# A change to a kernel

A Trainium2 kernel in Tile. Each change is traced through the code before it is run; then its result is given, and at the end why.

## The inputs

From the reference program:

~~~python
D_MODEL = 1024
BATCH = 1
SEQ = 512
DEPTH = 1
PLE_DIM = 256
NORM_EPS = 1e-6
DA_HEADS = 4
DA_HEAD_DIM = 64
DA_V_DIM = 2 * DA_HEAD_DIM
DA_QK = DA_HEADS * 2 * DA_HEAD_DIM
DA_WIDTH = DA_HEADS * DA_V_DIM
DA_IN_WIDTH = 2 * DA_QK + DA_WIDTH
ROPE_THETA = 500000.0
ROT_DIM = DA_HEAD_DIM // 4
Q_BLOCK = 128
RW_HEAD = 64
RW_WIDTH = D_MODEL - DA_WIDTH
RW_HEADS = RW_WIDTH // RW_HEAD
DECAY_LORA = 64
AAA_LORA = 64
GATE_LORA = 128
RW_IN_WIDTH = 3 * RW_WIDTH + DECAY_LORA + AAA_LORA + GATE_LORA
RW_GN_EPS = 64e-5
IN_WIDTH = DA_IN_WIDTH + RW_IN_WIDTH
PEER_HEADS = 8
N_KEYS = 128
N_EXPERTS = N_KEYS * N_KEYS
PEER_TOPK = 16
PEER_QDIM = 256
PEER_HALF = PEER_QDIM // 2
TOKEN_BLOCK = 128
kernel_name = "hymba_diffattn_rwkv7_peer_block"
~~~

The reference program's inputs, by name, type and shape:

~~~text
x: float32 [1, 512, 1024]
p: float32 [1, 1, 512, 256]
positions: int32 [1, 512]
norm_mix_g: float32 [1, 1024]
w_in: float32 [1, 1024, 3328]
lam_q1: float32 [1, 64]
lam_k1: float32 [1, 64]
lam_q2: float32 [1, 64]
lam_k2: float32 [1, 64]
da_subln_g: float32 [1, 128]
rw_mu: float32 [1, 1792]
rw_w0: float32 [1, 512]
rw_w_up: float32 [1, 64, 512]
rw_a0: float32 [1, 512]
rw_a_up: float32 [1, 64, 512]
rw_g_up: float32 [1, 128, 512]
rw_k_k: float32 [1, 512]
rw_k_a: float32 [1, 512]
rw_r_k: float32 [1, 8, 64]
rw_ln_g: float32 [1, 512]
rw_ln_b: float32 [1, 512]
w_out: float32 [1, 1024, 1024]
norm_ffn_g: float32 [1, 1024]
peer_w_q: float32 [1, 1024, 2048]
peer_sub_keys: float32 [1, 8, 2, 128, 128]
peer_u: float32 [1, 16384, 1024]
peer_v: float32 [1, 16384, 1024]
norm_ple_g: float32 [1, 1024]
ple_gate_w: float32 [1, 1024, 1024]
ple_proj_w: float32 [1, 256, 1024]
norm_final_g: float32 [1024]
~~~

## The kernel

This version passes the check below. Parts that the changes do not touch are left out, as marked.

~~~python
import math
from contextlib import ExitStack
import numpy as np
import concourse.bass as bass
import concourse.tile as tile
from concourse import mybir
F32 = mybir.dt.float32
F32R = mybir.dt.float32r
F16 = mybir.dt.float16
I32 = mybir.dt.int32
U32 = mybir.dt.uint32
AF = mybir.ActivationFunctionType
OP = mybir.AluOpType
AX = mybir.AxisListType
PSUM = bass.MemoryType.PSUM
T = 512
D = 1024
NB = 4
# ... lines 19 to 37 left out
def bcast_row(ap, n):
    return bass.AP(tensor=ap.tensor, offset=ap.offset, ap=[[0, 128], [1, n]])
def by_row(ap):
    return bass.AP(tensor=ap.tensor, offset=ap.offset, ap=[[512, 4], [2048, 32], [1, 512]])
class Kernel:
# ... lines 43 to 46 left out
    def debug(self, name, src, dst=None):
        if name in self.dbg:
            self.nc.sync.dma_start(self.a[name] if dst is None else dst, src)
# ... lines 50 to 58 left out
    def pool(self, ctx, name, bufs=1, **kw):
        if kw.get("space") != bass.MemoryType.DRAM:
            kw["reuse_waits"] = "tile"
        return ctx.enter_context(self.tc.tile_pool(name=name, bufs=bufs, **kw))
# ... lines 63 to 66 left out
    def rsqrt(self, pool, x, cols, name):
        nc = self.nc
        half = pool.tile([128, cols], F32, name=name + "h")
        nc.vector.tensor_scalar(half, x, -0.5, None, op0=OP.mult)
# ... lines 71 to 73 left out
        nc.vector.tensor_scalar(guess, bits, -1.0, float(0x5F3759DF), op0=OP.mult, op1=OP.add)
        y, t = guess.bitcast(F32), bits.bitcast(F32)
        for _ in range(3):
            nc.vector.tensor_tensor(t, y, half, op=OP.mult)
            nc.vector.tensor_tensor(t, t, y, op=OP.mult)
            nc.vector.scalar_tensor_tensor(y, t, 1.5, y, op0=OP.add, op1=OP.mult)
        return y
    def rstd(self, pool, ss, n, eps, cols=1, name="rs"):
        r = pool.tile([128, cols], F32, name=name + "m")
        self.nc.vector.tensor_scalar(r, ss, 1.0 / n, eps, op0=OP.mult, op1=OP.add)
        return self.rsqrt(pool, r, cols, name)
    def behind(self, i, first):
        self.tc.add_manual_dep(i.ins, first.ins.name, mybir.DependencyInfo(
            mybir.DependencyClass.NoSync, mybir.DependencyReason.DATA), reason="order")
    def squares(self, scr, h, ss):
        self.behind(self.nc.scalar.activation(scr, h, AF.Square, accum_out=ss), self.last_hi)
# ... lines 90 to 93 left out
    def split_later(self, hi, lo, src, eng=None, g=None):
        nc = self.nc
        eng = eng or nc.vector
        if g is not None and eng is nc.gpsimd:
            eng.tensor_scalar(src, src, g, None, op0=OP.mult)
            g = None
        self.last_hi = nc.scalar.activation(hi, src, AF.Copy, **({} if g is None else {"scale": g}))
        def rest():
            if g is None:
# ... lines 103 to 108 left out
    def transpose_split(self, psum, xn, hi, lo, t0=0, k_to=0, tag="tp"):
        nc = self.nc
        nk = xn.shape[1] // 128
        for k0 in range(0, nk, 4):
# ... lines 113 to 116 left out
            d = slice(k_to + k0, k_to + k0 + kn)
            self.split(hi[:, d, t0:t0 + 128], lo[:, d, t0:t0 + 128], ps[:, :kn, :])
    def fetch(self, src, pattern=None):
        raw = self.wp.tile([128, D], F32, name="wraw", tag="raw", bufs=3)
        n = 1
        for x in src.shape[1:]:
            n *= x
        self.nc.sync.dma_start(raw[:, :n] if len(src.shape) == 2 else
                               raw[:, :n].rearrange("p (k n) -> p k n", k=src.shape[1]), src)
        return raw[:, :n]
    def halves_of(self, n):
        whi = self.wp.tile([128, D], F32R, name="whi", tag="hi", bufs=2)
        wlo = self.wp.tile([128, D], F32R, name="wlo", tag="lo", bufs=2)
        return whi[:, :n], wlo[:, :n]
    def halves(self, raw, eng=None):
        whi, wlo = self.halves_of(raw.shape[1])
        self.split(whi, wlo, raw, eng)
        return whi, wlo
    def stream(self, w, c0, n, nk=KC, eng=None, g=None):
        for k in range(0, nk, 2):
            raw = self.fetch(w[k * 128:(k + 2) * 128, c0:c0 + n].rearrange("(k p) n -> p k n", k=2))
            if g is None:
                hi, lo = self.halves(raw, eng)
            else:
                hi, lo = self.halves_of(raw.shape[1])
            for j in range(2):
                s = slice(j * n, (j + 1) * n)
                if g is not None:
                    self.split(hi[:, s], lo[:, s], raw[:, s], eng, g[:, k + j:k + j + 1])
                yield k + j, hi[:, s], lo[:, s]
# ... lines 147 to 149 left out
    def proj_steps(self, psum, hi, lo, w, c0, n, consume, nk=KC, eng=None, g=None, among={}):
        nc = self.nc
        accs = [psum.tile([128, 512], F32, name=f"acc{b}", tag="acc", bufs=4) for b in range(NB)]
        for k, whi, wlo in self.stream(w, c0, n, nk, eng, g):
            for step in among.get(k, ()):
                step()
            for b in range(NB):
                s = slice(b * 128, b * 128 + 128)
# ... lines 158 to 161 left out
            if k < nk - 1:
                yield
        for b in range(NB):
            consume(b, accs[b][:, :n])
        yield
    def resident(self, pool, w, ks, eng=None, g=None):
        out = []
        for k in ks:
            raw = self.fetch(w[k * 128:(k + 1) * 128, :])
            if k < 2:
                hi, lo = self.halves_of(raw.shape[1])
# ... lines 173 to 175 left out
            self.split(hi, lo, raw, eng[k % len(eng)] if eng else None, None if g is None else g[:, k:k + 1])
            out.append((hi, lo))
        return out
    def proj_block(self, psum, hi, lo, w, consume, bufs=4):
        for e in range(2):
            self.proj_parts(psum, [(hi, lo, e)], w, [lambda ps: consume(e, ps)], bufs)
    def proj_parts(self, psum, parts, w, consumers, bufs=4):
        nc = self.nc
        outs = [psum.tile([128, 512], F32, name="accr", tag="acc", bufs=bufs) for _ in parts]
        for k, (whi, wlo) in enumerate(w):
            for o, (hi, lo, e) in zip(outs, parts):
                d = slice(512 * e, 512 * e + 512)
                hk, lk = (x[k // 4][:, k % 4] if isinstance(x, list) else x[:, k] for x in (hi, lo))
                nc.tensor.matmul(o, hk, whi[:, d], start=(k == 0), stop=False)
                nc.tensor.matmul(o, hk, wlo[:, d], start=False, stop=False)
                nc.tensor.matmul(o, lk, whi[:, d], start=False, stop=(k == len(w) - 1))
        for o, consume in zip(outs, consumers):
            consume(o)
    def mixer_consts(self, pool):
        nc, a = self.nc, self.a
        def same_chunk(t, keep_le=None):
            v = t.rearrange("p (c r) -> p c r", c=4)
            nc.gpsimd.affine_select(v, v, pattern=[[-32, 4], [0, 32]], base=0, channel_multiplier=1,
                                    compare_op=OP.is_ge, fill=0.0)
            nc.gpsimd.affine_select(v, v, pattern=[[32, 4], [0, 32]], base=31, channel_multiplier=-1,
                                    compare_op=OP.is_ge, fill=0.0)
            if keep_le == 0:
                nc.gpsimd.affine_select(t, t, pattern=[[1, 128]], base=0, channel_multiplier=-1,
                                        compare_op=OP.is_ge, fill=0.0)
            elif keep_le == 1:
                nc.gpsimd.affine_select(t, t, pattern=[[1, 128]], base=0, channel_multiplier=-1,
                                        compare_op=OP.is_gt, fill=0.0)
            elif keep_le == 2:
                nc.gpsimd.affine_select(t, t, pattern=[[-1, 128]], base=0, channel_multiplier=1,
                                        compare_op=OP.is_gt, fill=0.0)
        self.tri_le = pool.tile([128, 128], F32, name="tri_le")
        nc.gpsimd.memset(self.tri_le, -EXPH)
        same_chunk(self.tri_le, 0)
# ... lines 214 to 223 stand in the diff
                                compare_op=OP.is_ge, fill=0.0)
        nc.gpsimd.affine_select(self.chunk_ind, self.chunk_ind, pattern=[[32, 4]], base=31, channel_multiplier=-1,
                                compare_op=OP.is_ge, fill=0.0)
        causal = pool.tile([128, 128], F32, name="causal")
        nc.gpsimd.memset(causal, 0.0)
        nc.gpsimd.affine_select(causal, causal, pattern=[[-1, 128]], base=0, channel_multiplier=1,
                                compare_op=OP.is_ge, fill=MASK)
        self.causal = pool.tile([128, 128], F32R, name="causal_r")
        nc.gpsimd.tensor_copy(self.causal, causal)
        self.ident_r = pool.tile([128, 128], F32R, name="ident_r")
        nc.gpsimd.tensor_copy(self.ident_r, self.ident)
        self.w_up = pool.tile([65, 512], F32, name="w_up")
        nc.sync.dma_start(self.w_up[0:64, :], a["rw_w_up"])
        nc.sync.dma_start(self.w_up[64:65, :], a["rw_w0"])
        self.a_up = pool.tile([65, 512], F32, name="a_up")
        nc.sync.dma_start(self.a_up[0:64, :], a["rw_a_up"])
        nc.sync.dma_start(self.a_up[64:65, :], a["rw_a0"])
        self.k_k = self.load_bcast(pool, "rw_k_k", 512)
        self.k_a = self.load_bcast(pool, "rw_k_a", 512)
        self.r_k = self.load_bcast(pool, "rw_r_k", 512)
    def late_consts(self, pool):
        nc, a = self.nc, self.a
        self.g_up = pool.tile([128, 512], F32, name="g_up")
# ... lines 247 to 251 left out
    def lambdas(self, pool):
# ... lines 253 to 261 left out
        self.behind(nc.scalar.activation(e, e, AF.Exp), self.last_z)
        self.nlam = pool.tile([128, 1], F32, name="nlam")
        nc.vector.tensor_sub(self.nlam, e[:, 1:2], e[:, 0:1])
        nc.vector.tensor_scalar(self.nlam, self.nlam, -LAM_INIT, None, op0=OP.add)
    def rope_tables(self, pool, tmp):
# ... lines 267 to 277 left out
        nc.vector.tensor_tensor(ang, pf[:, :, None].to_broadcast([128, NB, 8]),
                                freq[:, None, :].to_broadcast([128, NB, 8]), op=OP.mult)
# ... lines 280 to 293 left out
        def reduce(y, name):
            q = f(name + "q")
            nc.vector.tensor_scalar(q, y, 1.0 / (2 * math.pi), MAGIC, op0=OP.mult, op1=OP.add)
            nc.vector.tensor_scalar(q, q, MAGIC, None, op0=OP.subtract)
            for c in P:
                nc.vector.scalar_tensor_tensor(y, q, -c, y, op0=OP.mult, op1=OP.add)
        def high(y, step, name):
            h = f(name)
            m = MAGIC * step
            nc.vector.tensor_scalar(h, y, m, None, op0=OP.add)
# ... lines 304 to 308 left out
        terms = []
        for step, nme in ((2.0 ** 20, "h2"), (2.0 ** 9, "h1")):
            h = high(x0, step, nme)
            c = parts(math.remainder(step, 2 * math.pi), 12)
            y = f(nme + "y")
            nc.vector.tensor_scalar(y, h, c[0] / step, None, op0=OP.mult)
            reduce(y, nme)
            for cc in c[1:]:
                nc.vector.scalar_tensor_tensor(y, h, cc / step, y, op0=OP.mult, op1=OP.add)
            terms.append(y)
        reduce(x0, "x0")
        for y in terms:
            nc.vector.tensor_add(x0, x0, y)
        reduce(x0, "xr")
        self.sin = pool.tile([128, NB, 8], F32, name="sin")
        self.cos = pool.tile([128, NB, 8], F32, name="cos")
        lim = 3.1415925
        nc.vector.tensor_scalar(x0, x0, lim, -lim, op0=OP.min, op1=OP.max)
        self.behind(nc.scalar.activation(self.sin.rearrange("p b j -> p (b j)"), x0, AF.Sin), self.last_z)
        w = f("xw")
        nc.vector.tensor_scalar(x0, x0, math.pi / 2, None, op0=OP.add)
        nc.vector.tensor_scalar(w, x0, math.pi, -2 * math.pi, op0=OP.is_gt, op1=OP.mult)
        nc.vector.tensor_add(x0, x0, w)
# ... lines 332 to 340 stand in the diff
        zt = {}
        mu = self.p2("mu")
        nc.sync.dma_start(mu[:, :n], bcast_row(self.a["rw_mu"][:, g0:g0 + n], n))
        def consume(b, ps):
            zt[b] = self.p2("z")
            self.last_z = nc.scalar.activation(zt[b][:, :n], ps, AF.Copy, scale=rs[:, b:b + 1])
            if b == NB - 1:
                for x in range(NB):
                    shift(x)
        def shift(b):
            z, zp = zt[b], self.p2("zp")
            nc.sync.dma_start(zp[1:113, :n], z[0:112, :n])
            nc.sync.dma_start(zp[113:128, :n], z[112:127, :n])
            if b == 0:
                nc.vector.memset(zp[0:1, :n], 0.0)
            else:
                nc.sync.dma_start(zp[0:1, :n], zt[b - 1][127:128, :n])
            nc.gpsimd.tensor_tensor(zp[:, :n], zp[:, :n], z[:, :n], op=OP.subtract)
            nc.gpsimd.tensor_tensor(zp[:, :n], zp[:, :n], mu[:, :n], op=OP.mult)
            o = alloc()
            nc.gpsimd.tensor_tensor(o, z[:, :n], zp[:, :n], op=OP.add)
            zs[b] = o
        return zs, consume
    def rw_keys(self, k):
        nc, sm, p2 = self.nc, self.small, self.p2
        kk = p2("kk")
        self.behind(nc.vector.tensor_mul(kk, k, self.k_k), self.last_lo)
        sq = p2("ksq")
        self.behind(nc.scalar.activation(sq, kk, AF.Square), self.last_hi)
        nr = sm.tile([128, 8], F32, name="knr")
        nc.vector.tensor_reduce(nr, sq.rearrange("p (h i) -> p h i", h=8), axis=AX.X, op=OP.add)
# ... lines 372 to 374 left out
        nc.vector.tensor_tensor(kk3, kk3, nr[:, :, None].to_broadcast([128, 8, 64]), op=OP.mult)
        return kk
    def rw_prepare(self, b, psum, r, k, v, kk, lx, st):
        nc = self.nc
        ident, sm, p2, p4 = self.ident, self.small, self.p2, self.p4
        st["v"] = v
        nc.sync.dma_start(by_row(self.d_v[b]), v)
        self.behind(nc.scalar.activation(lx[:, 0:64], lx[:, 0:64], AF.Tanh), self.mark)
        self.behind(nc.scalar.activation(lx[:, 128:256], lx[:, 128:256], AF.Sigmoid), self.mark)
# ... lines 384 to 390 left out
        st["lg"] = sm.tile([128, 128], F32, name="lg", bufs=NB)
        nc.vector.tensor_copy(st["lg"], pt[:, 2, :])
        p1 = psum.tile([128, 512], F32, name="plw", tag="mm")
        nc.tensor.matmul(p1, lw[:, 0, :], self.w_up, start=True, stop=True)
        sw = p2("sw")
        nc.scalar.activation(sw, p1, AF.Sigmoid)
        pa = psum.tile([128, 512], F32, name="pla", tag="mm")
        nc.tensor.matmul(pa, lw[:, 1, :], self.a_up, start=True, stop=True)
        aa = p2("aa")
        nc.scalar.activation(aa, pa, AF.Sigmoid)
        pc = psum.tile([128, 512], F32, name="pcum", tag="mm")
        nc.tensor.matmul(pc, self.tri_le, sw, start=True, stop=True)
        e_in, e_inv, e_ex, e_end = p2("e_in"), p2("e_inv"), p2("e_ex"), p2("e_end")
        self.anchor = nc.vector.scalar_tensor_tensor(e_ex, sw, EXPH, pc, op0=OP.mult, op1=OP.add)
# ... lines 405 to 407 left out
        pr = psum.tile([128, 512], F32, name="prem", tag="mm")
        nc.tensor.matmul(pr, self.tri_gt, sw, start=True, stop=True)
        nc.scalar.activation(e_end, pr, AF.Exp)
# ... lines 411 to 413 left out
        st["pc"] = sm.tile([128, 4, 4], F32, name="pcc", bufs=NB)
        nc.scalar.activation(st["pc"], pp, AF.Exp)
        yield
        ka = p2("ka")
        nc.vector.scalar_tensor_tensor(ka, aa, 1.0, self.k_a, op0=OP.subtract, op1=OP.mult)
        k2 = k
        nc.vector.scalar_tensor_tensor(k2, ka, 1.0, k, op0=OP.add, op1=OP.mult)
        al, rt = e_ex, e_in
        nc.vector.scalar_tensor_tensor(al, kk, -1.0, e_ex, op0=OP.mult, op1=OP.mult)
        nc.sync.dma_start(self.d_xg[b][:, 0:512], al)
        nc.vector.tensor_mul(rt, r, e_in)
        self.anchor = nc.vector.tensor_mul(aa, aa, kk)
        yield
        be, kt = p2("be"), p2("kt")
        nc.vector.tensor_mul(be, aa, e_inv)
        nc.vector.tensor_mul(kt, k2, e_inv)
        bon = e_inv
        nc.vector.tensor_mul(bon, r, k2)
        nc.vector.tensor_mul(bon, bon, self.r_k)
        st["bonus"] = sm.tile([128, 8], F32, name="bonus", bufs=NB)
        bh, kh = aa, k2
        nc.vector.tensor_mul(bh, aa, e_end)
        self.anchor = nc.vector.tensor_mul(kh, k2, e_end)
        nc.sync.dma_start(by_row(self.d_bh[b]), bh)
        nc.sync.dma_start(by_row(self.d_kh[b]), kh)
        yield
        nc.vector.tensor_reduce(st["bonus"], bon.rearrange("p (h i) -> p h i", h=8), axis=AX.X, op=OP.add)
        art = p4("art", [128, 4, 2, 128])
        bet, ktt = p2("beT"), p2("ktT")
        st["rtT"] = p2("rtT", [128, 4, 128])
        for src, dst in ((be, bet), (al, art[:, :, 0, :]), (rt, art[:, :, 1, :]), (kt, ktt)):
            pt = psum.tile([128, 4, 128], F32, name="ptr", tag="tp")
            for m in range(4):
                nc.tensor.transpose(pt[:, m, :], src[:, m * 128:(m + 1) * 128], ident)
            if dst is bet or dst is ktt:
                nc.scalar.activation(dst, pt.rearrange("p m t -> p (m t)"), AF.Copy)
            else:
                nc.scalar.activation(dst, pt, AF.Copy)
# ... lines 452 to 491 stand in the diff
        x, pr = (self.p2(y, [128, 16, 32]) for y in ("sol_x", "sol_p"))
        uf, xf = (y.rearrange("p s t -> p (s t)") for y in (u, x))
        nc.gpsimd.memset(x, 0.0)
        for par in range(2):
            q = slice(64 * par, 64 * par + 64)
            nc.sync.dma_start(uf[q], self.ad[half])
            nc.gpsimd.memset(xf[q, par:512:34], 1.0)
# ... lines 499 to 505 stand in the diff
        td = self.td[half]
        for par in range(2):
            dst = bass.AP(tensor=td.tensor, offset=td.offset + 32 * par, ap=[[1024, 64], [64, 16], [1, 32]])
            nc.sync.dma_start(dst, x[64 * par:64 * par + 64])
    def rw_solved(self, b, st, post, psum):
        nc = self.nc
        tt = self.p4("tt", [128, 8, 128])
        nc.gpsimd.memset(tt, 0.0)
        for c in range(4):
            q = slice(32 * c, 32 * c + 32)
            td = self.td[b // 2]
            src = bass.AP(tensor=td.tensor, offset=td.offset + (b % 2 * 32 + c * 8) * 1024,
                          ap=[[32, 32], [1024, 8], [1, 32]])
            nc.sync.dma_start(tt[q, :, 32 * c:32 * c + 32], src)
        xg = self.p4("xg", [128, 2, 512])
        nc.sync.dma_start(xg.rearrange("p x c -> p (x c)"), self.d_xg[b])
        st["bh"], st["yk"] = self.p2("bhr"), self.p2("ykr")
        nc.sync.dma_start(st["bh"], by_row(self.d_bh[b]))
        nc.sync.dma_start(st["yk"], self.d_yk[b])
        st["bk"], st["uv"] = self.p4("bk", [128, 4, 4, 64]), self.p4("uv", [128, 4, 4, 64])
        for par in range(2):
            o = 64 * par
            for dst, x in ((st["bk"][o:o + 32], self.d_bh[b]), (st["bk"][o + 32:o + 64], self.d_kh[b]),
                           (st["uv"][o + 32:o + 64], self.d_v[b])):
                nc.sync.dma_start(dst.rearrange("p c m i -> p (c m) i"), bass.AP(tensor=x.tensor, offset=x.offset + o,
                                                                                 ap=[[2048, 32], [128, 16], [1, 64]]))
        wu = post.tile([128, 2, 8, 64], F32, name="wu", bufs=2)
        for q in range(2):
            ps = psum.tile([128, 4, 2, 64], F32, name="pwu", tag="mm")
            for h in range(4):
                d = slice((4 * q + h) * 64, (4 * q + h) * 64 + 64)
                nc.tensor.matmul(ps[:, h, :, :], tt[:, 4 * q + h, :], xg[:, :, d], start=True, stop=True)
            nc.scalar.activation(wu[:, :, 4 * q:4 * q + 4, :], ps.rearrange("p h x v -> p x h v"), AF.Copy)
        st["wu"] = wu
        for c in range(4):
            for par in range(2):
                nc.sync.dma_start(st["uv"][64 * par:64 * par + 32, c], wu[32 * c:32 * c + 32, 1, par::2, :])
        mt = self.p4("mt", [128, 4, 4, 64])
        for c in range(4):
            q = slice(32 * c, 32 * c + 32)
            pm = psum.tile([128, 4, 64], F32, name="pmt", tag="mm")
            for h in range(8):
                m, o = h // 2, 64 * (h % 2)
                nc.tensor.matmul(pm[o:o + 64, m, :], wu[q, 0, h, :], st["bh"][q, h * 64:h * 64 + 64],
                                 start=True, stop=True)
# ... lines 551 to 559 stand in the diff
        nc = self.nc
        st["s"] = []
        s = s_in
        for c in range(4):
            st["s"].append(s)
            if b == NB - 1 and c == 3:
                break
            ps = psum.tile([128, 4, 64], F32, name="pst", tag="tp")
            last = s is None
            for h in range(8):
                m, o = h // 2, 64 * (h % 2)
                nc.tensor.matmul(ps[o:o + 64, m, :], st["bk"][o:o + 64, c, m, :], st["uv"][o:o + 64, c, m, :],
                                 start=(m == 0), stop=last and m == 3, skip_group_check=True)
            new = self.p2("state", [128, 4, 64])
            if s is None:
                nc.vector.tensor_copy(new, ps)
            else:
                for h in range(8):
                    m, o = h // 2, 64 * (h % 2)
                    nc.tensor.matmul(ps[o:o + 64, m, :], st["mt"][o:o + 64, c, m, :], s[o:o + 64, m, :],
                                     start=False, stop=(m == 3), skip_group_check=True)
                nc.vector.tensor_tensor(new, s, st["pc"][:, :, c, None].to_broadcast([128, 4, 64]), op=OP.mult)
                nc.vector.tensor_tensor(new, ps, new, op=OP.add)
            s = new
            yield
        st["after"] = s
    def rw_out(self, b, st, psum, out):
        nc = self.nc
        sm = self.small
        p3 = psum.tile([128, 512], F32, name="plg", tag="mm")
        nc.tensor.matmul(p3, st["lg"], self.g_up, start=True, stop=True)
        g = self.p2("rwg")
        nc.scalar.activation(g, p3, AF.Copy)
        bv = self.p2("bv", [128, 8, 64])
        nc.gpsimd.tensor_tensor(bv, st["v"].rearrange("p (h v) -> p h v", h=8),
                                st["bonus"][:, :, None].to_broadcast([128, 8, 64]), op=OP.mult)
        bvf = bv.rearrange("p h v -> p (h v)")
        nc.gpsimd.tensor_tensor(bvf, bvf, self.ln_b, op=OP.add)
        y = self.p2("y", [128, 8, 64])
# ... lines 599 to 611 stand in the diff
                o, q = slice(64 * par, 64 * par + 64), slice(32 * c, 32 * c + 32)
                nc.tensor.matmul(py[par][q, m, :], st["rp"][o, m, q], s[o, m, :], start=False,
                                 stop=(m == 3), skip_group_check=True)
        for par in range(2):
            nc.vector.tensor_tensor(y[:, par:8:2, :], py[par], yk[:, par:8:2, :], op=OP.add)
        mean = sm.tile([128, 8], F32, name="mean")
        nc.vector.tensor_reduce(mean, y, axis=AX.X, op=OP.add)
        nc.vector.tensor_scalar(mean, mean, 1.0 / 64, None, op0=OP.mult)
        nc.vector.tensor_tensor(y, y, mean[:, :, None].to_broadcast([128, 8, 64]), op=OP.subtract)
        sq = self.p2("ysq", [128, 8, 64])
        nc.scalar.activation(sq, y, AF.Square)
        var = sm.tile([128, 8], F32, name="var")
        nc.vector.tensor_reduce(var, sq, axis=AX.X, op=OP.add)
        r = self.rstd(sm, var, 64, 64e-5, cols=8, name="grs")
        nc.vector.tensor_tensor(y, y, r[:, :, None].to_broadcast([128, 8, 64]), op=OP.mult)
        yf = y.rearrange("p h v -> p (h v)")
        nc.vector.tensor_mul(yf, yf, self.ln_g)
        nc.vector.tensor_add(yf, yf, bvf)
        nc.vector.tensor_mul(out, yf, g)
    def da_prepare(self, b, z, zT, psum):
        nc = self.nc
        v = z.rearrange("p (g d) -> p g d", g=8)
        t1, t2 = v[:, :, 0:8], v[:, :, 8:16]
        cos = self.cos[:, b, None, :].to_broadcast([128, 8, 8])
        sin = self.sin[:, b, None, :].to_broadcast([128, 8, 8])
# ... lines 637 to 642 left out
        nc.vector.tensor_tensor(t2, m[:, 2], m[:, 3], op=OP.add)
# ... lines 644 to 647 left out
        if isinstance(hi, list):
            for i in range(2):
                d = slice(b * 128, b * 128 + 128)
# ... lines 651 to 653 left out
    def da_block(self, b, qT, kT, vs, psum, out):
# ... lines 655 to 658 left out
        st = sm.tile([128, 4, 4], F32, name="sm")
        for h in range(4):
            pq = self.p4("pexp", [128, 2, 512])
            p = [pq[:, 0], pq[:, 1]]
            ps = [psum.tile([128, 512], F32, name="psS", tag="acc", bufs=4) for c in range(2)]
            for i, j in ((0, 0), (0, 1), (1, 0)):
                for c in range(2):
                    o = slice(64 * c, 64 * c + 64)
                    nc.tensor.matmul(ps[c][:, :nk], qT[i][o, h, :], kT[j][h // 2][o, h % 2, :nk],
                                     start=i + j == 0, stop=i == 1)
            for c in range(2):
                nc.tensor.matmul(ps[c][:, b * 128:nk], self.ident_r, self.causal, start=False, stop=True,
                                 skip_group_check=True)
# ... lines 672 to 679 left out
            self.anchor = nc.vector.scalar_tensor_tensor(p[0][:, :nk], p[1][:, :nk], f, p[0][:, :nk], op0=OP.mult, op1=OP.add)
# ... lines 681 to 683 left out
            if h % 2 == 0:
                ah2 = self.p4("ah", [128, 2, 4, 128])
            ah = ah2[:, h % 2]
            nc.scalar.activation(ah[:, :b + 1, :], pt[:, :b + 1, :], AF.Copy)
            av.append(ah)
            yield
        po = psum.tile([128, 4, 128], F32, name="po", tag="acc", bufs=4)
# ... lines 691 to 697 left out
        sq = self.p2("osq", [128, 4, 128])
        nc.scalar.activation(sq, po, AF.Square)
        nc.vector.tensor_reduce(ss, sq, axis=AX.X, op=OP.add)
# ... lines 701 to 707 left out
    def ple_proj(self, psum):
        a = self.a
        w = [self.halves(self.fetch(a["ple_proj_w"][k * 128:(k + 1) * 128, :]), self.nc.gpsimd) for k in range(2)]
        hi, lo = (self.p4(f"p{x}", [128, 2, T], F32R) for x in ("hi", "lo"))
        raw = self.fetch(a["pT"].rearrange("(k p) t -> p k t", k=2))
        self.split(*(x.rearrange("p k t -> p (k t)") for x in (hi, lo)), raw, self.nc.gpsimd)
        yield
        for b in range(NB):
            s = slice(b * 128, b * 128 + 128)
            for e in range(2):
                def eat(ps):
                    o = self.p2("pp")
                    self.nc.scalar.activation(o, ps, AF.Copy)
                    self.nc.sync.dma_start(self.pd[b][:, 512 * e:512 * e + 512], o)
                self.proj_parts(psum, [(hi[:, :, s], lo[:, :, s], e)], w, [eat])
                yield
    def mixers(self, ocat_pool, psum):
        tc, nc, a = self.tc, self.nc, self.a
        w = a["w_in"]
        with ExitStack() as ctx:
            dram = self.pool(ctx, "mx_dram", space=bass.MemoryType.DRAM)
            self.ad = [dram.tile([64, 1024], F32, name=f"ad{i}") for i in range(2)]
            self.td = [dram.tile([64, 1024], F32, name=f"td{i}") for i in range(2)]
            self.d_xg = [dram.tile([128, 1024], F32, name=f"d_xg{b}") for b in range(NB)]
            self.d_bh, self.d_kh, self.d_v, self.d_yk = ([dram.tile([128, 512], F32, name=f"d_{x}{b}") for b in range(NB)]
                                               for x in ("bh", "kh", "v", "yk"))
# ... lines 734 to 742 left out
            self.pages = self.pool(ctx, "mx_pages")
            ssx = cpool.tile([128, NB], F32, name="ss_mix")
            def columns(k):
                xt = self.p4("xt", [128, 2, T])
                nc.sync.dma_start(xt, a["xT"][k * 128:(k + 2) * 128, :].rearrange("(k p) t -> p k t", k=2))
                self.split(hi[:, k:k + 2], lo[:, k:k + 2], xt)
            def square(b):
                x = self.p4("xb")
# ... lines 751 to 754 left out
            p2, p4 = self.p2, self.p4
# ... lines 756 to 760 left out
            for tag, c0, n in (("k", 512, 512), ("l", 1536, 256), ("r", 0, 512), ("v", 1024, 512)):
                z, consume = self.shift_group(rs, (lambda: self.small.tile([128, 256], F32, name="zsl", bufs=NB))
                                              if tag == "l" else (lambda: p2("zs")), c0, n)
# ... lines 764 to 769 left out
            zd, qT, kT, vs = {}, {}, [[p4(f"kT{x}{i}", [128, 2, T], F32R) for i in range(2)]
                                  for x in ("hi", "lo")], {}
            def eat_z(b, ps):
                zd[b] = p2("z")
                nc.scalar.activation(zd[b], ps, AF.Copy, scale=rs[:, b:b + 1])
            def eat_v(b, ps):
                vs[b] = p2("dav")
                nc.scalar.activation(vs[b], ps, AF.Copy, scale=rs[:, b:b + 1])
            sts = [{} for b in range(NB)]
            solve = self.rw_solve(0)
            def projections():
                for i, eat in enumerate((eat_z, eat_z, eat_v)):
                    yield from self.proj_steps(psum, hi, lo, w, 512 * i, 512, eat, g=g)
                    for b in range(NB) if i < 2 else ():
                        if i == 0:
                            qT[b] = [p2(f"qT{x}", [128, 4, 128], F32R) for x in ("hi", "lo")]
                        self.da_prepare(b, zd[b], kT if i else qT[b], psum)
                        if b % DAP == DAP - 1:
                            yield
# ... lines 789 to 805 left out
            def rw():
                s = None
                for b in range(NB):
                    self.rw_solved(b, sts[b], post, psum)
                    yield
                    yield from self.rw_states(b, sts[b], s, psum)
                    s = sts[b]["after"]
                    self.rw_out(b, sts[b], psum, ocat[b][:, 512:1024])
                    yield
            def da():
                for b in range(NB):
                    yield from self.da_block(b, qT[b], kT, vs, psum, ocat[b][:, 0:512])
# ... lines 818 to 837 left out
    def out_proj(self, ocat, first, h, ss, psum):
        nc, a = self.nc, self.a
        with ExitStack() as ctx:
# ... lines 841 to 845 left out
            for b in range(NB):
                T_of[b] = first if b == 0 else [act.tile([128, KC, 128], F32R, name=f"o{x}{b}") for x in ("hi", "lo")]
                self.transpose_split(psum, ocat[b][:, 0:512], *T_of[b], tag="mm")
                self.transpose_split(psum, ocat[b][:, 512:1024], *T_of[b], k_to=4, tag="mm")
                if b == 1:
                    w += self.resident(act, a["w_out"], range(2, KC), (nc.vector, nc.gpsimd))
                def eat(b, e, ps):
                    d = slice(512 * e, 512 * e + 512)
                    nc.vector.tensor_tensor(h[b][:, d], ps, h[b][:, d], op=OP.add)
                    scr = act.tile([128, 512], F32, name="sqo", bufs=2)
# ... lines 856 to 861 left out
    def top16(self, tmp, src, n, vals, idx):
# ... lines 863 to 865 left out
        rest = tmp.tile([128, n], F32, name=f"rest{n}", bufs=2)
# ... lines 867 to 869 left out
    def retrieve(self, hi, lo, pool):
# ... lines 871 to 874 left out
        runs, n = [], 0
# ... lines 876 to 878 left out
        with ExitStack() as ctx:
# ... lines 880 to 882 left out
            keys = qp.tile([128, 16, 128], F32, name="keys", bufs=1)
            nc.sync.dma_start(keys, a["sub_keys"])
            num = qp.tile([128, n], F16, name="num", bufs=1)
            nc.gpsimd.iota(num, pattern=[[1, n]], base=0, channel_multiplier=0,
                           allow_small_or_imprecise_dtypes=True)
            with ExitStack() as c2:
                psum = self.pool(c2, "q_psum", 4, space=PSUM)
                for cg in range(4):
                    accs = [psum.tile([128, 512], F32, name=f"accq{j}", tag="acc") for j in range(4)]
                    for k, whi, wlo in self.stream(a["peer_w_q"], cg * 512, 512, eng=nc.gpsimd if cg else nc.vector):
                        for j in range(4):
                            q = slice(j * 128, j * 128 + 128)
# ... lines 895 to 898 left out
                    for j in range(4):
                        nc.scalar.activation(qT[:, j, :], accs[j], AF.Copy)
# ... lines 901 to 907 left out
            for b in (1, 2, 3, 0):
# ... lines 909 to 911 left out
                nc.vector.tensor_tensor(g, g, mx[:, :, None].to_broadcast([128, 8, 16]), op=OP.subtract)
                nc.scalar.activation(g, g, AF.Exp)
                sm = tmp.tile([128, 8], F32, name="gsm")
                nc.vector.tensor_reduce(sm, g, axis=AX.X, op=OP.add)
                nc.vector.reciprocal(sm, sm)
                nc.vector.tensor_tensor(g, g, sm[:, :, None].to_broadcast([128, 8, 16]), op=OP.mult)
        return ids, best
    def pick(self, b, cg, ps, tmp, num, n, runs, ids, best):
# ... lines 920 to 928 left out
        row = tmp.tile([128, 2, 16], F32, name="srow")
        nc.scalar.activation(row, sf[:, :, 0, :], AF.Copy, scale=float(NKEY))
        cand = tmp.tile([128, 2, n], F32, name="cand")
        cid = tmp.tile([128, 2, n], F32, name="cid")
        for i, ni, nj, at in runs:
            shape = [128, 2, ni, nj]
            nc.vector.tensor_tensor(cand[:, :, at:at + ni * nj].rearrange("p h (i j) -> p h i j", j=nj),
                                    sv[:, :, 0, i:i + ni, None].to_broadcast(shape),
                                    sv[:, :, 1, None, 0:nj].to_broadcast(shape), op=OP.add)
# ... lines 938 to 949 left out
        nc.vector.tensor_copy(p16, pos[:, :, :, None].to_broadcast([128, 2, 16, 2]))
        oh = tmp.tile([128, 2, 16, n], F16, name="oh1")
        for j in range(2):
            nc.vector.tensor_tensor(oh[:, j].rearrange("p k (c d) -> p k c d", d=2),
                                    num.rearrange("p (c d) -> p c d", d=2)[:, None].to_broadcast([128, 16, n // 2, 2]),
                                    p16[:, j, :, None, :].to_broadcast([128, 16, n // 2, 2]), op=OP.is_equal)
        for j in range(2):
            sel = tmp.tile([128, 16, n], F32, name="sel")
            nc.gpsimd.tensor_tensor(sel, oh[:, j], cid[:, j, None, :].to_broadcast([128, 16, n]), op=OP.mult)
            self.sels.append((ids[b][:, 2 * cg + j, :], sel))
    def sum_up(self):
        for x, sel in self.sels:
            self.nc.vector.tensor_reduce(x, sel, axis=AX.X, op=OP.add)
        self.sels = []
    def peer(self, outer, acc0, hdram, rp, hi, lo, xn0, u2, close):
# ... lines 965 to 974 left out
        with ExitStack() as ctx:
            dram = self.pool(ctx, "pe_dram", space=bass.MemoryType.DRAM)
# ... lines 977 to 979 left out
            ahead = [dram.tile([128, NT], F32, name=f"ahead{n}") for n in range(AHEAD)]
# ... lines 981 to 985 left out
            def halves(tick, eng=nc.vector):
                kind, c = tick
                raw = weights[tick]
                weights[tick] = self.halves_of(raw.shape[1])
# ... lines 990 to 992 left out
            def hidden(c, psum, among=()):
                whi, wlo = weights.pop(("H", c))
                ps = psum.tile([128, NT], F32, name="phid", tag="hid")
                for k in range(KC):
                    s = slice(k * 128, k * 128 + 128)
# ... lines 998 to 1002 left out
                if c < AHEAD:
                    g = rp.tile([128, D], F32, name="row", bufs=ROWS)[:, :NT]
                else:
                    g = cp.tile([128, NT], F32, name="gelu", bufs=3)
# ... lines 1007 to 1011 left out
            def recall(c):
                if c < AHEAD:
                    cs[c] = cp.tile([128, NT], F32, name="gelu", bufs=3)
# ... lines 1015 to 1051 left out
            for b in range(1, NB):
                s = slice((b - 1) * 128, b * 128)
# ... lines 1054 to 1056 left out
                it = rp.tile([128, D], F32, name="row", bufs=ROWS)[:, :NT].bitcast(I32)
# ... lines 1058 to 1061 left out
                nc.vector.tensor_copy(ij[:, :, s, :], it[:, 1:3, :, None].to_broadcast([128, 2, 128, 2]))
                g2 = pt[:, 1, :, None].to_broadcast([128, 128, 2])
# ... lines 1064 to 1067 left out
            def gate_hot(grp, q):
# ... lines 1069 to 1071 left out
                s = slice(q * TB, q * TB + TB)
                def spread(v, n):
                    return v[:, s, None, :].to_broadcast([128, TB, n // 2, 2])
                def pairs(x):
                    return x.rearrange("p t (n d) -> p t n d", d=2)
                def count(c0, n):
                    return iot[:, c0:c0 + n].rearrange("p (n d) -> p n d", d=2)[:, None].to_broadcast([128, TB, n // 2, 2])
# ... lines 1079 to 1084 left out
            def gate_dense(grp, at, jj, gi, psum):
                ps = psum.tile([128, TB, GRP], F32, name="pg", tag="g")
# ... lines 1087 to 1090 left out
                nc.scalar.activation(o, ps.rearrange("p t i -> p i t"), AF.Copy)
# ... lines 1092 to 1105 left out
            def combine(c, psum, among=()):
                vhi, vlo = weights.pop(("V", c))
                chi, clo = cs.pop(c)
                for b in range(NB - 1):
                    s = slice(b * 128, b * 128 + 128)
# ... lines 1111 to 1113 left out
                    for lhs, rhs in ((chi, vhi), (chi, vlo), (clo, vhi)):
                        for e in range(2):
                            nc.tensor.matmul(outs[b, e], lhs[:, s], rhs[:, 512 * e:512 * e + 512],
                                             start=(c == 0 and rhs is vhi and lhs is chi),
                                             stop=(c == NKEY - 1 and lhs is clo))
# ... lines 1119 to 1128 left out
            def issue(upto):
                while state["issued"] < min(upto, len(queue)):
# ... lines 1131 to 1134 left out
                    row = rp.tile([128, D], F32, name="row", bufs=ROWS)
                    nc.gpsimd.indirect_dma_start(out=row, out_offset=None, in_=a["peer_u" if kind == "U" else "peer_v"],
                                                 in_offset=bass.IndirectOffsetOnAxis(ap=idx[:, k:k + 1], axis=0))
                    rows[kind, k] = row
            def use():
# ... lines 1140 to 1148 left out
                elif kind == "V":
                    row = rows.pop((kind, k))
                    nc.vector.scalar_tensor_tensor(acc0, row, hid0[:, k:k + 1], acc0, op0=OP.mult, op1=OP.add)
                else:
                    s = slice(k * 16, k * 16 + 16)
# ... lines 1154 to 1164 left out
            with tc.manual_schedule():
# ... lines 1166 to 1175 left out
                for i in range(AHEAD, len(ticks)):
                    kind, n = ticks[i]
                    fetch((ticks + [("T", k) for k in range(3)])[i + 3])
                    if i + 3 >= len(ticks):
                        r = rp.tile([128, D], F32, name="row", bufs=ROWS)
# ... lines 1181 to 1212 left out
        return ph, [acc0] + res, outs, [list(x) for x in zip(*first_T)], g_ple, [weights["T", k] for k in range(3)]
    def tail(self, psum, h, outs, first, g, begun):
        tc, nc, a = self.tc, self.nc, self.a
        with ExitStack() as ctx:
# ... lines 1217 to 1239 left out
            def add(b):
                for e in range(2):
                    d = slice(512 * e, 512 * e + 512)
                    nc.vector.tensor_tensor(h[b][:, d], outs[b - 1, e], h[b][:, d], op=OP.add)
            def squares(b):
                ssb = tmp.tile([128, 1], F32, name="ss")
                nc.scalar.activation(tmp.tile([128, D], F32, name="sqs", bufs=1), h[b], AF.Square, accum_out=ssb)
                self.rms(rs[:, b:b + 1], ssb)
            def part(b, c0, n, ks, order):
                for k in ks:
                    if k == order[0]:
                        accs[b, c0] = psum.tile([128, 512], F32, name="accr", tag=next(banks))[:, :n]
                    o, d = accs[b, c0], slice(c0, c0 + n)
                    hk, lk = (x[k // 4][:, k % 4] if isinstance(x, list) else x[:, k] for x in hs[b])
# ... lines 1254 to 1256 left out
            def eat(b, c0, n, i):
                d = slice(c0, c0 + n)
                sg = tmp.tile([128, 512], F32, name="psg")[:, :n]
                last = nc.scalar.activation(sg, accs.pop((b, c0)), AF.Sigmoid, scale=rs[:, b:b + 1])
                if (b, c0 + n) == (NB - 1, D):
                    self.behind(nc.scalar.activation(tmp.tile([128, 1], F32, name="early"), self.eps, AF.Sqrt), last)
# ... lines 1263 to 1265 left out
            def finish(b, n):
                r = tmp.tile([128, 1], F32, name="ssr")
                nc.vector.tensor_reduce(r, ss[b][:, :n], axis=AX.X, op=OP.add)
# ... lines 1269 to 1272 left out
                for e in range(2):
                    d = slice(512 * e, 512 * e + 512)
# ... lines 1275 to 1281 left out
            add(1)
            weight(1)
            add(2)
            weight(2)
            weight(3)
            for b in range(1, NB):
# ... lines 1288 to 1291 left out
                if b == 1:
                    add(3)
# ... lines 1294 to 1311 left out
    def build(self):
        nc, a = self.nc, self.a
        with ExitStack() as ctx:
            base = self.pool(ctx, "base")
            self.setup(base, self.pool(ctx, "weights"))
            dram = self.pool(ctx, "dram", space=bass.MemoryType.DRAM)
            self.pd = [dram.tile([128, D], F32, name=f"pd{b}") for b in range(NB)]
# ... lines 1319 to 1321 left out
                def tile(s, *args, **kw):
                    s.pool = s.pool or self.pool(octx, "ocat", side="right")
                    return s.pool.tile(*args, **kw)
# ... lines 1325 to 1336 left out
            g = self.load_bcast(inp, "norm_ffn_g", D, bufs=1)
# ... lines 1338 to 1340 left out
            hd = [dram.tile([128, D], F32, name=f"hd{b}") for b in range(1, NB)]
            with ExitStack() as c2:
# ... lines 1343 to 1350 left out
                with ExitStack() as c3:
                    psum = self.pool(c3, "n2_ps", 2, space=PSUM)
                    for b in range(NB):
# ... lines 1354 to 1357 left out
                        for d in (slice(0, 512), slice(512, D)):
# ... lines 1359 to 1365 left out
                for src, dst in ((hi, dhi), (lo, dlo)):
                    nc.sync.dma_start(dst.bitcast(F32), src[:, :, 128:].bitcast(F32))
# ... lines 1368 to 1401 left out
def kernel(**inputs):
# ... lines 1403 to 1407 left out
    for n, v in laid.items():
        arrays[f"in_{n}_dram"] = v
        aps[n] = nc.dram_tensor(f"in_{n}_dram", v.shape, mybir.dt.from_np(v.dtype), kind="ExternalInput").ap()
# ... lines 1411 to 1415 left out
~~~

## The check

Each version is built for the chip and then run in the instruction-level simulator with its race detector on. The run must end, and the outputs must be finite and agree with the reference within bounds. A version can fail by a data race, a semaphore race, a deadlock, NaN or inf, wrong values, a read of memory that it has not written, or a refusal by the build. The simulator fills memory that was never written with NaN and refuses most reads of bytes that still belong to an earlier tile. Tile gives a tile its slot at its first write; tiles of one tag take their slots in the order in which the code first writes them, while other ready work may be reordered; a deadlock over slots is found when the kernel is built.

## Change 1, to the kernel above

~~~diff
--- before.py
+++ after.py
@@ -214,10 +214,14 @@
         self.tri_gt = pool.tile([128, 128], F32, name="tri_gt")
         nc.gpsimd.memset(self.tri_gt, -EXPH)
         same_chunk(self.tri_gt, 2)
-        self.mask2 = pool.tile([128, 2, 128], F32, name="mask2")
-        nc.gpsimd.memset(self.mask2, 1.0)
-        same_chunk(self.mask2[:, 0, :], 1)
-        same_chunk(self.mask2[:, 1, :], 0)
+        full = self.p2("mask", [128, 2, 128])
+        nc.gpsimd.memset(full, 1.0)
+        same_chunk(full[:, 0, :], 1)
+        same_chunk(full[:, 1, :], 0)
+        self.mask2 = pool.tile([128, 2, 32], F32, name="mask2")
+        for c in range(4):
+            q = slice(32 * c, 32 * c + 32)
+            nc.gpsimd.tensor_copy(self.mask2[q], full[q, :, q])
         self.chunk_ind = pool.tile([128, 4], F32, name="chunk_ind")
         nc.gpsimd.memset(self.chunk_ind, -EXPH)
         nc.gpsimd.affine_select(self.chunk_ind, self.chunk_ind, pattern=[[-32, 4]], base=0, channel_multiplier=1,
@@ -332,9 +336,9 @@
         nc.vector.tensor_scalar(x0, x0, lim, -lim, op0=OP.min, op1=OP.max)
         nc.scalar.activation(self.cos.rearrange("p b j -> p (b j)"), x0, AF.Sin)
     def p2(self, name, shape=(128, 512), dt=F32):
-        return self.pages.tile(list(shape), dt, name=name, tag="p2", bufs=26)
+        return self.pages.tile(list(shape), dt, name=name, tag="p2", bufs=32)
     def p4(self, name, shape=(128, 1024), dt=F32):
-        return self.pages.tile(list(shape), dt, name=name, tag="p4", bufs=15)
+        return self.pages.tile(list(shape), dt, name=name, tag="p4", bufs=12)
     def shift_group(self, rs, alloc, g0, n):
         nc = self.nc
         zs = {}
@@ -452,40 +456,39 @@
                 if src is rt:
                     self.anchor = nc.vector.tensor_copy(st["rtT"], pt)
         yield
-        aab, aak, ark = (p4(x, [128, 8, 128]) for x in ("aab", "aak", "ark"))
-        st["arb"] = p4("arb", [128, 8, 128])
-        for lhs, d0, d1 in ((bet, aab, st["arb"]), (ktt, aak, ark)):
-            for m2 in range(2):
-                ps = [psum.tile([128, 2, 2, 128], F32, name="psA", tag="mm") for s in range(2)]
-                for mm in range(2):
-                    m = 2 * m2 + mm
-                    for s in range(2):
-                        q = slice(64 * s, 64 * s + 64)
-                        nc.tensor.matmul(ps[s][:, mm, :, :], lhs[q, m * 128:(m + 1) * 128], art[q, m, :, :],
-                                         start=True, stop=True)
-                for s in range(2):
-                    h = slice(4 * m2 + s, 4 * m2 + s + 3, 2)
-                    nc.vector.tensor_tensor(d0[:, h, :], ps[s][:, :, 0, :],
-                                            self.mask2[:, None, 0, :].to_broadcast([128, 2, 128]), op=OP.mult)
-                    self.anchor = nc.vector.tensor_tensor(
-                        d1[:, h, :], ps[s][:, :, 1, :], self.mask2[:, None, 1, :].to_broadcast([128, 2, 128]),
-                        op=OP.mult)
-            yield
-            if lhs is bet:
+        st["ab"] = self.diagonal(psum, bet, art, "ab")
+        yield
+        for c in range(4):
+            ad = self.ad[b // 2]
+            dst = bass.AP(tensor=ad.tensor, offset=ad.offset + (b % 2 * 32 + c * 8) * 1024,
+                          ap=[[32, 32], [1024, 8], [1, 32]])
+            nc.sync.dma_start(dst, st["ab"][32 * c:32 * c + 32, :, 0, :])
+        ak = self.diagonal(psum, ktt, art, "ak")
+        yield
+        for x, dram in ((0, self.d_xg[b][:, 512:1024]), (1, self.d_yk[b])):
+            pg = psum.tile([128, 8, 64], F32, name="pg", tag="mm")
+            for h in range(8):
                 for c in range(4):
                     q = slice(32 * c, 32 * c + 32)
-                    ad = self.ad[b // 2]
-                    dst = bass.AP(tensor=ad.tensor, offset=ad.offset + (b % 2 * 32 + c * 8) * 1024,
-                                  ap=[[32, 32], [1024, 8], [1, 32]])
-                    nc.sync.dma_start(dst, aab[q, :, 32 * c:32 * c + 32])
-        for x, dram in ((aak, self.d_xg[b][:, 512:1024]), (ark, self.d_yk[b])):
-            pg = psum.tile([128, 8, 64], F32, name="pg", tag="mm")
-            for h in range(8):
-                nc.tensor.matmul(pg[:, h, :], x[:, h, :], v[:, h * 64:h * 64 + 64], start=True, stop=True)
+                    nc.tensor.matmul(pg[q, h, :], ak[q, h, x, :], v[q, h * 64:h * 64 + 64], start=True, stop=True)
             g = p2("akv")
             nc.scalar.activation(g, pg.rearrange("p h v -> p (h v)"), AF.Copy)
             nc.sync.dma_start(dram, g)
             yield
+    def corners(self):
+        return [(i % 2, (i // 2 + 2 * (i % 2)) % 4) for i in range(8)]
+    def diagonal(self, psum, lhs, art, name):
+        nc = self.nc
+        ps = psum.tile([128, 8, 2, 32], F32, name="psA", tag="mm")
+        for m in range(4):
+            for s, c in self.corners():
+                q, d = slice(64 * s, 64 * s + 64), slice(32 * c, 32 * c + 32)
+                nc.tensor.matmul(ps[d, 2 * m + s, :, :], lhs[q, m * 128 + 32 * c:m * 128 + 32 * c + 32], art[q, m, :, d],
+                                 start=True, stop=True)
+        a = self.p2(name, [128, 8, 2, 32])
+        self.anchor = nc.vector.tensor_tensor(a, ps, self.mask2[:, None, :, :].to_broadcast([128, 8, 2, 32]),
+                                              op=OP.mult)
+        return a
     def rw_solve(self, half):
         nc = self.nc
         u = self.p4("sol_u", [128, 32, 32])
@@ -499,7 +502,7 @@
         nc.gpsimd.memset(uf[:, 0:1024:33], 1.0)
         for t in range(1, 32):
             n, m = (t + 1) // 2, t + 1
-            (self.behind if half == 1 and t == 1 else (lambda i, j: i))(nc.vector.tensor_tensor(pr[:, :n, :m], x[:, :n, :m],
+            (self.behind if half == 2 else (lambda i, j: i))(nc.vector.tensor_tensor(pr[:, :n, :m], x[:, :n, :m],
                                                 u[:, None, :m, t].to_broadcast([128, n, m]), op=OP.mult), self.anchor)
             nc.vector.tensor_reduce(x[:, :n, t], pr[:, :n, :m], axis=AX.X, op=OP.add)
             yield
@@ -551,9 +554,11 @@
             nc.scalar.activation(mt[:, c, :, :], pm, AF.Copy)
         st["mt"] = mt
         pr = psum.tile([128, 4, 128], F32, name="prp", tag="mm")
-        for h in range(8):
-            m, o = h // 2, 64 * (h % 2)
-            nc.tensor.matmul(pr[o:o + 64, m, :], wu[:, 0, h, :], st["arb"][:, h, :], start=True, stop=True)
+        for m in range(4):
+            for par, c in self.corners():
+                o, q = slice(64 * par, 64 * par + 64), slice(32 * c, 32 * c + 32)
+                nc.tensor.matmul(pr[o, m, q], wu[q, 0, 2 * m + par, :], st["ab"][q, 2 * m + par, 1, :],
+                                 start=True, stop=True)
         nc.vector.tensor_tensor(st["rtT"], pr, st["rtT"], op=OP.add)
         st["rp"] = st["rtT"]
     def rw_states(self, b, st, s_in, psum):
@@ -599,13 +604,12 @@
         yk = st["yk"].rearrange("p (h v) -> p h v", h=8)
         py = [psum.tile([128, 4, 64], F32, name="py", tag="mm") for par in range(2)]
         for m in range(4):
-            for par in range(2):
-                nc.tensor.matmul(py[par][:, m, :], st["arb"][:, 2 * m + par, :], st["wu"][:, 1, 2 * m + par, :],
-                                 start=(m == 0), stop=False, skip_group_check=True)
+            for par, c in self.corners():
+                q = slice(32 * c, 32 * c + 32)
+                nc.tensor.matmul(py[par][q, m, :], st["ab"][q, 2 * m + par, 1, :], st["wu"][q, 1, 2 * m + par, :],
+                                 start=(m == 0), stop=st["s"][c] is None and m == 3, skip_group_check=True)
         for m in range(4):
-            for i in range(8):
-                par = i % 2
-                c = (i // 2 + 2 * par) % 4
+            for par, c in self.corners():
                 s = st["s"][c]
                 if s is None:
                     continue
~~~

### Trace

1. The hunks, in order.
- Hunk 1: `mask2` shrinks to [128, 2, 32]. It is copied on GpSimd from the diagonal blocks of a new `p2("mask")` tile `full`.
- Hunk 2: tag `p2` goes from 26 to 32 slots, tag `p4` from 15 to 12.
- Hunk 3: `aab, aak, ark, arb` (p4) give way to `st["ab"]` and `ak` (p2, [128, 8, 2, 32]), built by `diagonal` in one PSUM tile `psA`. `pg` is now written by 32-row matmuls. The DMA to `ad` reads `st["ab"]`.
- Hunk 4: the manual edge in `rw_solve` is now tied to `half == 2`.
- Hunk 5: `pr` is written by 32 matmuls over `corners()`.
- Hunk 6: the first group into `py[par]` is split by chunk; the second loop uses `corners()`.

2. Hunk 1. Does `self.pages` exist when `mixer_consts` calls `self.p2`? `self.pages = self.pool(ctx, "mx_pages")` is printed; the call of `mixer_consts` is left out. The copy `full[q, :, q]` to `mask2[q]` has shape [32, 2, 32] on both sides and starts at partitions 0, 32, 64, 96. All 128 partitions of `mask2` are written from bytes set by `memset(full, 1.0)`. Both tiles are SBUF, so GpSimd may touch them.

3. Hunk 2, space. A p2 slot is 2 KiB and a p4 slot 4 KiB. Before: 26·2 + 15·4 = 112 KiB. After: 32·2 + 12·4 = 112 KiB. The total is unchanged.

4. Hunk 2, slots. Can 12 p4 slots starve? Four `arb` tiles lived from `rw_prepare` to `rw_out`, and three more were transient; all seven leave p4, which loses three slots. p2 gains six slots against four long-lived `ab` tiles, one `ak` and one brief `mask`. The counts balance; the driver that interleaves the generators is left out, so the peak cannot be formed.

5. `corners()` by hand: i=0 (0,0), 1 (1,2), 2 (0,1), 3 (1,3), 4 (0,2), 5 (1,0), 6 (0,3), 7 (1,1). All eight pairs occur once, and the formula equals the removed `par`, `c` lines.

6. `diagonal`, values. `ps` is 8·2·32 = 512 fp32, one bank. For m=0, (s,c)=(1,2): `lhs[64:128, 64:96]` against `art[64:128, 0, :, 64:96]` lands in `ps[64:96, 1]`, the chunk-2 block of head 1. For m=3, (1,1): `ps[32:64, 7]`. Every quadrant and head slot is written once with `start=True, stop=True`, so cleared bits harm nothing. The DMA source `st["ab"][32c:32c+32, :, 0, :]` equals the old `aab[q, :, 32c:32c+32]`.

7. `diagonal`, row tiles. `q = slice(64 * s, ...)` puts s=0 on array rows 0-63 and s=1 on rows 64-127. The old code gave each `s` its own PSUM tile; the new code has one. The Trainium skill, PSUM — Partial Sum Buffer, quotes the vendor that different row tiles may not access one bank at the same time, and reports the measured collision for one bank and quadrant. Neighbours i=0 and i=1 differ in quadrant (0 and 2). Quadrant 0 is written at i=0 from rows 0-63, at i=5 from rows 64-127, and again at the next m, i=0, three matmuls later, from rows 0-63. Quadrant 2 is written at i=1 (rows 64-127) and i=4 (rows 0-63). The Trainium skill, TensorE: Matmul & The Clock Gate, states that matmuls on different tiles run concurrently with starts about 4 ns apart, and start and end in program order. Program order thus does not make i=1 finish before i=4 starts. The columns are disjoint (`2m` and `2m+1`), so no data dependency joins them, and two TensorE writes get queue order only under Tile. Whether the matmul at i=2, which shares rows with i=0, forces a gap, the Trainium skill does not say. No printed line separates these writes: same bank, same quadrant, different row tiles.

8. `pg`. `pg[q, h, :]` from `ak[q, h, x, :]` and `v[q, ...]`: row tile c always writes quadrant c. Each quadrant of the bank sees one row tile only, so the pairing of step 7 does not arise. Values match, since the old full blocks were zero outside the diagonal chunk.

9. `pr`. The tile is 4·128 = 512 fp32, one bank. The output `pr[o, m, q]` covers partitions 64·par to 64·par+64, and the rows come from `wu[q, ...]`, row tile c. For m=0: i=0 writes partitions 0-63 from rows 0-31; i=1 writes 64-127 from rows 64-95; i=2 writes 0-63 from rows 32-63; i=3 writes 64-127 from rows 96-127. At i=0 and i=2 two row tiles write quadrants 0 and 1 of one bank, columns 0-31 and 32-63. These first four matmuls occupy four disjoint tiles of the array, so no shared row or column holds i=2 back until i=0 ends. The old loop contracted over all 128 rows, one row tile. For contrast, `pmt` allocates `pm` inside `for c in range(4)`, and `pst` and `py[par]` keep one row tile per quadrant or per tile. The new `pr` loop has no such separation, through m=3, on every block. All 512 columns are written before the add, and the values are right if the writes land.

10. `py`. In the first loop `py[par][q, m]` uses row tile c into quadrant c; `start=(m == 0)` clears each quadrant once, and m=1..3 overwrite cleared columns. The second loop accumulates from rows `o`, 64 wide. For `py[0]`, quadrant 3 is last written at m=3, i=6, from rows 96-127, and next at m=0, i=6 of the second loop from rows 0-63, eight matmuls later. The old first loop used all 128 rows, which overlap every later tile. This is a further change of row tile on one quadrant, weaker than step 9 and met later. For b=0, c=0 the state is None and `stop` is set at m=3.

11. Hunk 4. `half` indexes two-entry lists, so `half == 2` never holds. The edge was `NoSync` ordering; the data dependencies on `x`, `u` and `pr` stay with Tile. `self.anchor` remains assigned.

12. Weighing. Space is equal, operands start at 0, 32, 64 or 96, and the arithmetic matches. A slot deadlock at build is possible and would come first, but step 4 shows balanced counts. The writes from different row tiles into one bank and quadrant occur on every schedule: first in `diagonal` for b=0, and without any intervening shared tile in `pr`. The forecast is a PSUM bank conflict reported as a data race, with a pass possible if the queue spacing is taken as order.

Verdict before the run: it fails with a data race (chance of passing: 36 in 100).

### Result

The version failed with a data race.

~~~text
PsumBankConflict: PSUM bank conflict (core 0): PE WRITE(psA_1162) and the earlier PE WRITE(psA_1162) both use PSUM bank 6, partitions 64-95, and nothing orders them: the earlier instruction is PE instruction #509 and engine PE is only synchronized with PE instructions through #503. PSUM collision: two Tensor Engine matmuls from different row tiles (stationary operands at SBUF partitions 64 and 0, tiling mode 64x32) write the same PSUM bank quadrant (partitions 64-95 and 64-95) without ordering. The PE array runs different row tiles of one tiling mode concurrently; on trn2 this is NRT error 1004 (PSUM_COLLISION) at 4 or more fp32 columns per matmul and silently wrong sums at 1-2 columns.
Prior Instruction I-1164 :  PE Matmult out=[dt.float32@psA_1162_set+32832:[[512, 32], [1, 64]]] in=[dt.float32@art_1119_set+65600:[[1024, 64], [128, 2], [1, 32]], dt.float32@beT_1120_set+32832:[[512, 64], [1, 32]]] start_tensor_calc=True stop_tensor_calc=True tile_size=(64, 32) tile_position=(64, 64) 
Current Instruction I-1167 :  PE Matmult out=[dt.float32@psA_1162_set+32768:[[512, 32], [1, 64]]] in=[dt.float32@art_1119_set+64:[[1024, 64], [128, 2], [1, 32]], dt.float32@beT_1120_set+64:[[512, 64], [1, 32]]] start_tensor_calc=True stop_tensor_calc=True tile_size=(64, 32) tile_position=(0, 64) 
~~~

## Trying a fix

Step 7 found this fault. Prior I-1164 (PE #509) is m=0, corner (1,2), row tile 64; current I-1167 is corner (0,2), row tile 0. Both write `psA_1162`, bank 6, partitions 64-95, while PE is synchronized only through #503. Step 9's `pr` repeats the slip; step 10's `py` may.

~~~diff
--- before.py
+++ after.py
@@ -480,13 +480,14 @@
     def diagonal(self, psum, lhs, art, name):
         nc = self.nc
-        ps = psum.tile([128, 8, 2, 32], F32, name="psA", tag="mm")
+        ps = [psum.tile([128, 4, 2, 32], F32, name="psA", tag="mm") for s in range(2)]
         for m in range(4):
             for s, c in self.corners():
                 q, d = slice(64 * s, 64 * s + 64), slice(32 * c, 32 * c + 32)
-                nc.tensor.matmul(ps[d, 2 * m + s, :, :], lhs[q, m * 128 + 32 * c:m * 128 + 32 * c + 32], art[q, m, :, d],
+                nc.tensor.matmul(ps[s][d, m, :, :], lhs[q, m * 128 + 32 * c:m * 128 + 32 * c + 32], art[q, m, :, d],
                                  start=True, stop=True)
         a = self.p2(name, [128, 8, 2, 32])
-        self.anchor = nc.vector.tensor_tensor(a, ps, self.mask2[:, None, :, :].to_broadcast([128, 8, 2, 32]),
-                                              op=OP.mult)
+        for s in range(2):
+            self.anchor = nc.vector.tensor_tensor(a[:, s:8:2, :, :], ps[s],
+                                                  self.mask2[:, None, :, :].to_broadcast([128, 4, 2, 32]), op=OP.mult)
         return a
     def rw_solve(self, half):
@@ -554,11 +555,11 @@
             nc.scalar.activation(mt[:, c, :, :], pm, AF.Copy)
         st["mt"] = mt
-        pr = psum.tile([128, 4, 128], F32, name="prp", tag="mm")
-        for m in range(4):
-            for par, c in self.corners():
-                o, q = slice(64 * par, 64 * par + 64), slice(32 * c, 32 * c + 32)
-                nc.tensor.matmul(pr[o, m, q], wu[q, 0, 2 * m + par, :], st["ab"][q, 2 * m + par, 1, :],
-                                 start=True, stop=True)
-        nc.vector.tensor_tensor(st["rtT"], pr, st["rtT"], op=OP.add)
+        for c in range(4):
+            q = slice(32 * c, 32 * c + 32)
+            pr = psum.tile([128, 4, 32], F32, name="prp", tag="mm")
+            for h in range(8):
+                m, o = h // 2, 64 * (h % 2)
+                nc.tensor.matmul(pr[o:o + 64, m, :], wu[q, 0, h, :], st["ab"][q, h, 1, :], start=True, stop=True)
+            nc.vector.tensor_tensor(st["rtT"][:, :, q], pr, st["rtT"][:, :, q], op=OP.add)
         st["rp"] = st["rtT"]
     def rw_states(self, b, st, s_in, psum):
@@ -603,10 +604,12 @@
         y = self.p2("y", [128, 8, 64])
         yk = st["yk"].rearrange("p (h v) -> p h v", h=8)
-        py = [psum.tile([128, 4, 64], F32, name="py", tag="mm") for par in range(2)]
+        pin = psum.tile([128, 8, 64], F32, name="pin", tag="mm")
         for m in range(4):
             for par, c in self.corners():
                 q = slice(32 * c, 32 * c + 32)
-                nc.tensor.matmul(py[par][q, m, :], st["ab"][q, 2 * m + par, 1, :], st["wu"][q, 1, 2 * m + par, :],
-                                 start=(m == 0), stop=st["s"][c] is None and m == 3, skip_group_check=True)
+                nc.tensor.matmul(pin[q, 2 * m + par, :], st["ab"][q, 2 * m + par, 1, :],
+                                 st["wu"][q, 1, 2 * m + par, :], start=True, stop=True)
+        nc.vector.tensor_tensor(y, pin, yk, op=OP.add)
+        py = [psum.tile([128, 4, 64], F32, name="py", tag="mm") for par in range(2)]
         for m in range(4):
             for par, c in self.corners():
@@ -615,8 +618,12 @@
                     continue
                 o, q = slice(64 * par, 64 * par + 64), slice(32 * c, 32 * c + 32)
-                nc.tensor.matmul(py[par][q, m, :], st["rp"][o, m, q], s[o, m, :], start=False,
+                nc.tensor.matmul(py[par][q, m, :], st["rp"][o, m, q], s[o, m, :], start=(m == 0),
                                  stop=(m == 3), skip_group_check=True)
-        for par in range(2):
-            nc.vector.tensor_tensor(y[:, par:8:2, :], py[par], yk[:, par:8:2, :], op=OP.add)
+        for c in range(4):
+            if st["s"][c] is None:
+                continue
+            q = slice(32 * c, 32 * c + 32)
+            for par in range(2):
+                nc.vector.tensor_tensor(y[q, par:8:2, :], py[par][q], y[q, par:8:2, :], op=OP.add)
         mean = sm.tile([128, 8], F32, name="mean")
         nc.vector.tensor_reduce(mean, y, axis=AX.X, op=OP.add)
~~~

Each `psA`, `prp` and `py` tile now sees one row tile, and in `pin` row tile c writes only quadrant c. At most two `mm` tiles need to be open together, as before, and no SBUF is added. The skipped empty state leaves its `py` quadrant unread. The remaining risk is one that the race hid. A pass is the likelier outcome. Chance of passing: 77 in 100.

The patched version passed the check.

The patched version passed, which confirms the cause of the reported conflict; it was not run on a chip. The patch cures the fault. It gives up the single `psA` tile and the single `prp` tile, and the `py` sum is now formed by vector adds from `pin` and `py`. The `prp` and `py` hunks were not tested alone. The slot doubt did not come true.

## Why change 1 failed

What decides is the rule that the message gives and that step 7 cites: different row tiles of one tiling mode may not write one bank quadrant unordered. Disjoint columns do not help, and Tile adds only queue order. Before the change, one `psA` tile per `s` kept the row tiles apart; `pr` contracted over all 128 rows. A chip would be harmed: with 64 columns per matmul, above the 4 named, an overlap raises error 1004.

The trace in hindsight. Step 7 decided it and holds: it names quadrant 2, written at i=1 and at i=4, the reported pair. The result settles the doubts of steps 7 and 12 for the checker: the matmuls at i=2 and i=3 do not count as order.

Three details are off. Step 9 says that no shared row or column holds i=2 back, but i=0 and i=2 both write partitions 0-63, so they share array columns; their row tiles still differ. Step 9 also says that `py[par]` keeps one row tile per quadrant or per tile; that holds within each loop only, as step 10 shows. Step 10's eight matmuls hold for b > 0; for b=0 the two with c=0 are skipped and the distance is six.

The build succeeded, which closes step 2 (`self.pages`) and the slot doubt of step 4; both rested on left-out lines. Step 9's `pr` was not reached before the run stopped, and the patched version replaces it with one tile per chunk. Step 10's pair of loops was not reached either. It uses 32x32 and 64x32 stationary operands, two tiling modes, while the message speaks of one; step 10 did not weigh that. The patched version separates the two loops, so no run shown tests them in one tile.

To carry over. When a change splits matmuls into row tiles or merges PSUM tiles, list for each bank and 32-partition quadrant the start partitions of the stationary operands that write it. Two row tiles of one tiling mode that write one quadrant of a bank need separate PSUM tiles or something that orders the writes, even where their columns are disjoint.
